# A change to a kernel

A Trainium2 kernel in raw Bass. Each change is traced through the code before it is run; then its result is given, and at the end why.

## The inputs

From the reference program:

~~~python
D_MODEL = 1024
BATCH = 1
SEQ = 512
DEPTH = 2
CHUNK = 64
Q_BLOCK = 128
N_HEADS = 8
QK_NOPE_DIM = 128
QK_ROPE_DIM = 64
V_HEAD_DIM = 128
Q_LORA_RANK = 512
KV_LORA_RANK = 256
ROPE_THETA = 10000.0
MAX_POS_OFFSET = 16384
CONV_WIDTH = 3
D_FF = ((8 * D_MODEL // 3 + 255) // 256) * 256
RMS_EPS = 1e-6
N_MLA_LAYERS = (DEPTH + 1) // 2
N_CONV_LAYERS = DEPTH // 2
MLA_IN_DIM = Q_LORA_RANK + KV_LORA_RANK + QK_ROPE_DIM
kernel_name = "hybrid_mla_shortconv_swiglu_trunk"
_drawn_inputs = setup_inputs
def setup_inputs(seed: int = 0) -> dict:
    key = jax.random.key(seed)
    ks = jax.random.split(key, 24)
    def w(k, shape, fan_in):
        return jax.random.normal(k, shape, jnp.float32) * (fan_in ** -0.5)
    def gain(k, shape):
        return 1.0 + 0.05 * jax.random.normal(k, shape, jnp.float32)
    x = jax.random.normal(ks[0], (BATCH, SEQ, D_MODEL), jnp.float32)
    offset = jax.random.randint(ks[1], (BATCH, 1), 0, MAX_POS_OFFSET, dtype=jnp.int32)
    positions = (offset + jnp.arange(SEQ, dtype=jnp.int32)[None, :]).astype(jnp.int32)
    L_a, L_b = N_MLA_LAYERS, N_CONV_LAYERS
    return {
        "x": x,
        "positions": positions,
        "mla_norm": gain(ks[2], (L_a, D_MODEL)),
        "mla_w_in": w(ks[3], (L_a, D_MODEL, MLA_IN_DIM), D_MODEL),
        "mla_g_cq": gain(ks[4], (L_a, Q_LORA_RANK)),
        "mla_g_ckv": gain(ks[5], (L_a, KV_LORA_RANK)),
        "mla_w_uq": w(ks[6], (L_a, Q_LORA_RANK, N_HEADS * (QK_NOPE_DIM + QK_ROPE_DIM)), Q_LORA_RANK),
        "mla_w_ukv": w(ks[7], (L_a, KV_LORA_RANK, N_HEADS * (QK_NOPE_DIM + V_HEAD_DIM)), KV_LORA_RANK),
        "mla_w_o": w(ks[8], (L_a, N_HEADS * V_HEAD_DIM, D_MODEL), N_HEADS * V_HEAD_DIM),
        "conv_norm": gain(ks[9], (L_b, D_MODEL)),
        "conv_w_in": w(ks[10], (L_b, D_MODEL, 3 * D_MODEL), D_MODEL),
        "conv_w": w(ks[11], (L_b, CONV_WIDTH, D_MODEL), CONV_WIDTH),
        "conv_w_out": w(ks[12], (L_b, D_MODEL, D_MODEL), D_MODEL),
        "ffn_norm": gain(ks[13], (DEPTH, D_MODEL)),
        "ffn_w_gate": w(ks[14], (DEPTH, D_MODEL, D_FF), D_MODEL),
        "ffn_w_up": w(ks[15], (DEPTH, D_MODEL, D_FF), D_MODEL),
        "ffn_w_down": w(ks[16], (DEPTH, D_FF, D_MODEL), D_FF),
        "final_norm": gain(ks[17], (D_MODEL,)),
    }
def setup_inputs(seed=0):
    import zlib
    import numpy as np
    out = dict(_drawn_inputs(seed))
    spreads = {}
    factors = {'mla_norm': 3.256,
     'mla_g_cq': 5.611,
     'mla_g_ckv': 3.639,
     'ffn_norm': 3.196,
     'conv_norm': 4.398}
    for name, (base, spread) in spreads.items():
        noise = np.random.default_rng([zlib.crc32(name.encode()), seed]).standard_normal(out[name].shape)
        drawn = base * np.exp(spread * noise) if base else spread * noise
        out[name] = __import__('jax').numpy.asarray(drawn.astype(out[name].dtype))
    for name, factor in factors.items():
        out[name] = (out[name] * factor).astype(out[name].dtype)
    return out
~~~

## The kernel

This version passes the check below. Parts that the changes do not touch are left out, as marked.

~~~python
from collections import Counter
from contextlib import ExitStack, contextmanager
import math
import numpy as np
import concourse.bass as bass
from concourse import mybir
F32 = mybir.dt.float32
F32R = mybir.dt.float32r
I32 = mybir.dt.int32
ALU = mybir.AluOpType
ACT = mybir.ActivationFunctionType
AX_X = mybir.AxisListType.X
ds = bass.ds
P = 128
SEQ = 512
TOK = SEQ // P
D = 1024
KD = D // P
HEADS, NOPE, ROPE, VDIM = 8, 128, 64, 128
QRANK, KVRANK = 512, 256
KQ, KKV = QRANK // P, KVRANK // P
D_FF = (8 * D // 3 + 255) // 256 * 256
KF = D_FF // P
CONV = 3
EPS = 1e-6
SCALE = 1.0 / math.sqrt(NOPE + ROPE)
HALF = ROPE // 2
SLOT = KD * 2 * P
PAIRS = HEADS // 2
DOWN_K = [range(0, 8), range(8, 16), range(16, KF)]
# ... lines 31 to 40 left out
FREQ, SIGN, HALF_PI, HEAD_MASK = N_VEC, N_VEC + 1, N_VEC + 2, N_VEC + 3
N_COLS = N_VEC + 5
# ... lines 43 to 52 left out
HT = SEQ // 2
BLOCK = K_PAIRS * P
X_B11, X_B12, X_B21, X_B22, X_T1, X_T2, X_T3, X_T4, X_FORMS = range(9)
X_PAIR = X_FORMS * HT
# ... lines 57 to 66 left out
CONV_AT = HEAD_OUT_AT = (INNER_AT, INNER_AT + KD * TILE_BYTES)
SIN_AT, SQ_AT, SOFTMAX_AT = (INNER_AT + (2 * KD + i) * TILE_BYTES for i in range(3))
ARENA = INNER_AT + KF * TILE_BYTES
PI_BELOW = 3.1415925
ROUND = 1.5 * 2.0 ** 23
FIRST_K = ((0, 1), (1, 2), (2, 3), (3, 5), (5, KD))
FIRST_N = 3 * P
FIRST_PIECES = [(int(k0 >= 5), (k0 - 5 * (k0 >= 5)) * FIRST_N, (k1 - 5 * (k0 >= 5)) * FIRST_N) for k0, k1 in FIRST_K]
WARM_UP = 13
MASKED = -float(2.0 ** 93)
Q_BANKS, K_BANKS, V_BANKS, TURNED, HEAD_BANKS = (4, 5, 6), (1, 2), (4, 5), ((7, 0, 7, 0), (7, 0, 6, 0)), (3, 7)
# ... lines 78 to 83 stand in the diff
    rest, parts = 2 * math.pi, []
    for _ in range(2):
        exponent = math.floor(math.log2(rest))
        unit = 2.0 ** (exponent - 11)
        parts.append(math.floor(rest / unit) * unit)
        rest -= parts[-1]
    return parts + [rest]
class Tally:
    def __init__(self):
        self.base, self.here, self.per, self.i = Counter(), Counter(), {}, None
    def add(self, name, k=1):
        self.here[name] += k
        return self.now(name)
# ... lines 97 to 101 left out
    def loop(self, engine, rounds, **per):
        self.base, self.here = self.base + self.here, Counter()
        with engine.Fori(0, rounds) as i:
            self.per, self.i = per, i
            yield i
            assert dict(+self.here) == per, (dict(self.here), per)
        self.base += Counter({k: v * rounds for k, v in per.items()})
        self.here, self.per, self.i = Counter(), {}, None
# ... lines 110 to 115 left out
def build(nc, x, head_in, positions, weights_in, out):
    with ExitStack() as ctx:
        def sb(name, cols, dt=F32):
            return ctx.enter_context(nc.sbuf_tensor(name, [P, cols], dt))
        def sem(name):
            return ctx.enter_context(nc.semaphore(name))
# ... lines 122 to 125 left out
        vec, xT = head[:, 0:N_COLS], head[:, N_COLS:N_COLS + KD * SEQ]
# ... lines 127 to 145 left out
        work = sb("work", 6 * SEQ)
        cos = sb("cos", SEQ)
        rstd = sb("rstd", SEQ)
        acc = sb("acc", SEQ)
        ident, ones = sb("ident", P), sb("ones", P)
        row_max, exp_bias, row_sum, row_inv = (placed(n, SOFTMAX_AT + 32 * i, 8, F32)
                                               for i, n in enumerate(("row_max", "exp_bias", "row_sum", "row_inv")))
        (token_rms, token_sum, x_scale, x_scale2, latent_sum, latent_rms, latent_scale, query_sum, query_scale) = (
            numbers[:, k * TOK:(k + 1) * TOK] for k in range(9))
        eps, act_scratch = numbers[:, 9 * TOK:9 * TOK + 1], numbers[:, 9 * TOK + 1:9 * TOK + 2]
        bank = [ctx.enter_context(nc.psum_tensor(f"bank{b}", [P, SEQ], F32)) for b in range(8)]
        A, MID, HEAD_OUT = (a_hi, a_lo), (mid_hi, mid_lo), (oo_hi, oo_lo)
        CONV_IN, INNER, X = (u_hi, u_lo), (inner_hi, inner_lo), (x_hi, x_lo)
        LATENT = tuple(t[:, CKV:CKV + KKV * SEQ] for t in HEAD_OUT)
        def tile(t, m, n=SEQ):
            return t[:, m * SEQ:m * SEQ + n]
        x_tokens = [work[:, j % 3 * D:(j % 3 + 1) * D] for j in range(TOK)]
        query_squares = [acc[:, :], sq[:, :], work[:, 3 * SEQ:4 * SEQ], work[:, 4 * SEQ:5 * SEQ]]
        def piece(t, i):
            s, c0, c1 = FIRST_PIECES[i]
# ... lines 166 to 171 stand in the diff
        copies = [[t[:, g * HT:(g + 1) * HT] for t in (work[:, 5 * SEQ:6 * SEQ], acc, cos)] for g in range(2)]
        def gate_half(m, half):
            return work[:, (3 + m) * SEQ + half * HT:(3 + m) * SEQ + (half + 1) * HT]
        def gain(name, m):
            return vec[:, ds(m + VEC[name], 1)] if not isinstance(m, int) else vec[:, VEC[name] + m:VEC[name] + m + 1]
        SWAPPED = ((slice(0, ROPE), slice(ROPE, P)), (slice(ROPE, P), slice(0, ROPE)))
        def tap(t, m):
            return vec[:, VEC["conv_w"] + t * KD + m:VEC["conv_w"] + t * KD + m + 1]
# ... lines 180 to 192 left out
        w_split = [sem(f"w_split{s}") for s in range(2)]
        piece_split[3], piece_split[4] = w_split
        chunk_done = [sem(f"chunk_done{s}") for s in range(2)]
        drained = [sem(f"drained{b}") for b in range(8)]
        operand_ready = sem("operand_ready")
# ... lines 198 to 201 left out
        squares_added = sem("squares_added")
        stat_summed = sem("stat_summed")
# ... lines 204 to 207 left out
        tile_summed = sem("tile_summed")
# ... lines 209 to 215 left out
        scores_done = sem("scores_done")
        max_ready = sem("max_ready")
        rotary_done = sem("rotary_done")
        first_query_done = sem("first_query_done")
        inverse_ready = sem("inverse_ready")
        probs_ready = sem("probs_ready")
# ... lines 222 to 228 stand in the diff
        formed = [sem(f"formed{s}") for s in range(2)]
        sums_hi = [sem(f"sums_hi{s}") for s in range(2)]
        sums_split = [sem(f"sums_split{s}") for s in range(2)]
        product_done = {n: sem(f"product{n}_done") for n in (1, 2, 3, 5, 6)}
        product_copied = sem("product_copied")
        x_scaled, x_formed, x_hi_made, x_split = sem("x_scaled"), sem("x_formed"), sem("x_hi_made"), sem("x_split")
        gate_scaled, result_added = sem("gate_scaled"), sem("result_added")
        inner_ready = sem("inner_ready")
        step = sem("step")
# ... lines 238 to 240 left out
        def _(sp):
# ... lines 242 to 245 left out
            def load(s, c, n=SLOT):
                wait(sp, w_split[s], T.add(f"slot{s}") - 1)
# ... lines 248 to 277 left out
            for j in range(TOK - 1):
                sp.wait_ge(left_ready, j + 1)
                sp.wait_ge(right_ready, j + 1)
                sp.dma_start(out[j * P:(j + 1) * P, :], xT[:, j * D:(j + 1) * D]).then_inc(out_stored, 16)
            for half, ready in ((1, right_ready), (0, left_ready)):
                sp.wait_ge(ready, TOK)
                sp.dma_start(out[(TOK - 1) * P:, half * SEQ:(half + 1) * SEQ], y_half(TOK - 1, half)).then_inc(out_stored, 16)
            sp.wait_ge(out_stored, 16 * (TOK + 1))
        @block.gpsimd
        def _(pool):
# ... lines 288 to 290 left out
            def do(instruction):
                instruction.then_inc(own, 1)
                n[0] += 1
                pool.wait_ge(own, n[0])
# ... lines 295 to 297 left out
            def add_query_squares(m):
# ... lines 299 to 301 left out
                pool.tensor_tensor(acc[:, :], acc[:, :], query_squares[m], ALU.add).then_inc(query_squares_added, 1)
# ... lines 303 to 327 left out
        def _(pe):
            T = Tally()
            def open_bank(b):
                wait(pe, drained[b], T.add(f"b{b}") - 1)
            def taken(b):
                pe.wait_ge(drained[b], T.now(f"b{b}"))
            def product(o, lhs, rhs, start, stop):
                pe.matmul(o, lhs[0], rhs[0], start=start, stop=False, skip_group_check=True)
                pe.matmul(o, lhs[0], rhs[1], start=False, stop=False, skip_group_check=True)
                return pe.matmul(o, lhs[1], rhs[0], start=False, stop=stop, skip_group_check=True)
            def slot(s, c0):
                return w_hi[s][:, c0:c0 + P], w_lo[s][:, c0:c0 + P]
            def operand(buf, k):
                if buf is X:
                    c = k // 2 * X_PAIR + k % 2 * SEQ
                    return x_hi[:, c:c + SEQ], x_lo[:, c:c + SEQ]
                return tile(buf[0], k), tile(buf[1], k)
            def chunk(s, banks, buf, ks=range(KD), first=True, last=True, ready=None, n0=0):
                pe.wait_ge(w_split[s], T.add(f"slot{s}"))
                if first:
                    for b in banks:
                        open_bank(b)
                k_tiles(s, banks, buf, ks, first, last, ready, n0).then_inc(chunk_done[s], 1)
            def k_tiles(s, banks, buf, ks, first, last, ready=None, n0=0):
                for n, k in enumerate(ks):
# ... lines 353 to 356 left out
                    for m, b in enumerate(banks):
                        mm = product(bank[b][:, :], slot(s, ((n0 + n) * len(banks) + m) * P), operand(buf, k),
                                     first and n == 0, last and n == len(ks) - 1)
                return mm
            def stat(b, tiles):
                if tiles:
                    pe.wait_ge(squares_added, T.add("added", tiles))
                open_bank(b)
                pe.matmul(bank[b][:, :], ones[:, :], acc[:, :], start=True, stop=True).then_inc(stat_summed, 1)
            def token_stat(b, squares):
                open_bank(b)
                for j in range(TOK):
                    mm = pe.matmul(bank[b][:, j:j + 1], squares[:, j * P:(j + 1) * P], ones[:, 0:1], start=True, stop=True)
                mm.then_inc(stat_summed, 1)
            def spread(b, diagonals):
                open_bank(b)
                for j in range(TOK):
                    pe.wait_ge(token_scales, T.add("scales"))
                    mm = pe.matmul(bank[b][:, j * P:(j + 1) * P], ones[:, :], diagonals[:, j * P:(j + 1) * P], start=True, stop=True)
# ... lines 376 to 384 left out
            for i, (k0, k1) in enumerate(FIRST_K):
                s, c0, _ = FIRST_PIECES[i]
                pe.wait_ge(piece_split[i], 1)
                mm = k_tiles(s, first_banks, A, range(k0, k1), k0 == 0, k1 == KD, 0, n0=c0 // FIRST_N)
# ... lines 389 to 406 left out
            made = KD
            def key(s, h):
                b = K_BANKS[h]
                open_bank(b)
                for k in range(KKV):
                    mm = product(bank[b][:, :], slot(s, (k * 4 + h) * P), operand(LATENT, k), k == 0, k == KKV - 1)
# ... lines 413 to 415 left out
            def query(s, m, latents=None):
                b = Q_BANKS[m]
                open_bank(b)
                for k in range(KQ):
                    if latents is not None:
                        pe.wait_ge(drained[latents[k][0]], latents[k][1])
                    mm = product(bank[b][:, :], slot(s, (k * 3 + m) * P), operand(A, k), k == 0, k == KQ - 1)
# ... lines 423 to 428 left out
            def values(s):
                for j in range(TOK):
# ... lines 431 to 433 left out
                    for k in range(KKV):
                        c = tuple(t[:, k * SEQ + j * P:k * SEQ + (j + 1) * P] for t in LATENT)
                        wv = tuple(t[:, (k * 4 + 2) * P:(k * 4 + 4) * P] for t in (w_hi[s], w_lo[s]))
                        mm = product(bank[b][:, j % 2 * 2 * VDIM:(j % 2 + 1) * 2 * VDIM], c, wv, k == 0, k == KKV - 1)
# ... lines 438 to 456 left out
            def turn(h, tiles):
                for qi in tiles:
# ... lines 459 to 461 left out
                    for j in range(qi + 1):
                        p0 = PROB[h][qi] + j * P
                        tr = pe.transpose(bank[b][:, j * P:(j + 1) * P], work[:, p0:p0 + P], ident[:, :])
                    tr.then_inc(probs_turned, 1)
                return [(TURNED[h][qi], T.now(f"b{TURNED[h][qi]}")) for qi in tiles]
            def heads(turned, values_taken):
                for b, n in values_taken:
                    pe.wait_ge(drained[b], n)
                for h, o in enumerate(HEAD_BANKS):
# ... lines 471 to 473 left out
                    for j in range(TOK):
                        v0, p0, n = VV + (j * 2 + h) * VDIM, PT[h] + j * SEQ, SEQ - j * P
                        mm = product(bank[o][:, j * P:], tuple(t[:, v0:v0 + VDIM] for t in MID),
# ... lines 477 to 493 left out
            with T.loop(pe, PAIRS - 1, slot0=1, slot1=1, rope=1, probs=8, **ROUND_USES):
                values_taken = [(b, T.now(f"b{b}")) for b in V_BANKS]
                scores()
                pe.wait_ge(w_split[0], T.add("slot0"))
# ... lines 498 to 503 left out
                pe.wait_ge(w_split[1], T.add("slot1"))
# ... lines 505 to 511 left out
            def output(s, m, ks):
# ... lines 513 to 515 left out
                for k in ks:
                    mm = product(bank[b][:, :], slot(s, (k * 2 + m) * P), operand(HEAD_OUT, k), k == 0, k == HEADS - 1)
                return mm
            early, half = range(HEADS - 2), (HEADS - 2) // 2
            pe.wait_ge(w_split[0], T.add("slot0"))
# ... lines 521 to 524 left out
            pe.wait_ge(w_split[1], T.add("slot1"))
# ... lines 526 to 535 left out
            output(0, 1, last_two).then_inc(chunk_done[0], 1)
            output(1, 1, early[half:])
            output(1, 0, last_two)
            output(1, 1, last_two).then_inc(chunk_done[1], 1)
            for s in range(2):
                chunk(s, W_O_BANKS[s], HEAD_OUT)
            def winograd(s, b0):
                p, q, r, t = b0, b0 + 1, b0 + 2, b0 + 3
                def block_product(b, weights, block, form, start):
                    for k in range(K_PAIRS):
                        c, n = block * BLOCK + k * P, k * X_PAIR + form * HT
                        mm = product(bank[b][:, 0:HT], tuple(w[:, c:c + P] for w in weights),
                                     tuple(x[:, n:n + HT] for x in X), start and k == 0, k == K_PAIRS - 1)
                    return mm
                blocks, block_sums = (block_hi[s], block_lo[s]), (s_hi[s], s_lo[s])
                pe.wait_ge(w_split[s], T.add(f"slot{s}"))
                for b in range(b0, b0 + 4):
                    open_bank(b)
                block_product(p, blocks, 1, X_B11, True).then_inc(product_done[1], 1)
                pe.wait_ge(sums_split[s], T.add(f"sums{s}"))
                block_product(q, block_sums, 0, X_T1, True).then_inc(product_done[5], 1)
                block_product(r, blocks, 2, X_B21, True).then_inc(product_done[2], 1)
                pe.wait_ge(product_copied, T.add("copied"))
                block_product(p, block_sums, 1, X_T2, False).then_inc(product_done[6], 1)
                pe.wait_ge(product_copied, T.add("copied"))
                block_product(q, block_sums, 2, X_B22, False).then_inc(product_done[3], 1)
# ... lines 562 to 568 stand in the diff
                pe.wait_ge(x_split, T.add("x", 2 * K_PAIRS))
                with T.loop(pe, KF // 2 - 1, slot0=1, slot1=1, sums0=1, sums1=1, copied=6,
# ... lines 571 to 589 stand in the diff
                chunk(c % 2, [2 * (c % 3), 2 * (c % 3) + 1], A, ready=made if c == 0 else None)
                if c == 0:
                    stat(6, KD)
            made += KD
            with T.loop(pe, 2, slot0=1, slot1=1, b0=1, b1=1, b2=1, b3=1):
# ... lines 595 to 617 stand in the diff
            def split(s, n=SLOT):
                k = T.add(f"slot{s}")
                act.wait_ge(raw_loaded[s], (k - 1) * 16)
                act.wait_ge(chunk_done[s], k - 1)
                act.activation(w_hi[s][:, 0:n], raw[s][:, 0:n], ACT.Copy).then_inc(hi_split[s], 1)
            def rms(b, width):
                act.wait_ge(stat_summed, T.add("stat"))
                act.activation(bank[b][:, :], bank[b][:, :], ACT.Sqrt, bias=eps[:, 0:1], scale=1.0 / width).then_inc(rms_done, 1)
            def token_rms_of(b, width):
                act.wait_ge(stat_summed, T.add("stat"))
                act.activation(token_rms[:, :], bank[b][:, 0:TOK], ACT.Sqrt, bias=eps[:, 0:1], scale=1.0 / width).then_inc(drained[b], 1)
            def take(dst, src, scale=1.0):
                act.activation(dst, src, ACT.Copy, scale=scale).then_inc(hi_taken, 1)
            def square(src, dst, ring):
                if ring:
                    wait(act, squares_added, max(0, T.add("added") - ring))
                act.activation(dst, src, ACT.Square).then_inc(squared, 1)
# ... lines 635 to 646 left out
            def idle_sqrt():
                act.activation(act_scratch[:, :], eps[:, :], ACT.Sqrt)
# ... lines 649 to 656 left out
            def token_squares(js):
                for j in js:
                    act.wait_ge(tokens_loaded[j], 16)
                    act.activation(x_tokens[j], x_tokens[j], ACT.Square, accum_out=token_sum[:, j:j + 1]).then_inc(tokens_squared, 1)
            token_squares(range(TOK - 1))
            act.wait_ge(chunk_done[1], 1)
            for b, squares in zip(LATENT_BANKS, (acc, sq)):
                act.activation(squares[:, :], bank[b][:, :], ACT.Square).then_inc(latent_squared, 1)
            token_squares([TOK - 1])
            act.wait_ge(tokens_squared, TOK)
            act.activation(token_rms[:, :], token_sum[:, :], ACT.Sqrt, bias=eps[:, 0:1], scale=1.0 / D).then_inc(rms_done, 1)
            act.wait_ge(drained[7], T.add("b7"))
            act.activation(latent_rms[:, :], latent_sum[:, :], ACT.Sqrt, bias=eps[:, 0:1], scale=1.0 / KVRANK).then_inc(rms_done, 1)
            split(1)
            act.wait_ge(rms_spread, 1)
            act.activation(sq[:, :], bank[7][:, :], ACT.Copy).then_inc(drained[7], 1)
            act.wait_ge(rms_spread, 2)
            act.activation(rstd[:, :], bank[0][:, :], ACT.Copy).then_inc(drained[0], 1)
            act.wait_ge(angles_ready, 1)
            act.activation(sin[:, :], cos[:, :], ACT.Sin, scale=vec[:, SIGN:SIGN + 1]).then_inc(trig_done, 1)
            act.activation(cos[:, :], cos[:, :], ACT.Abs).then_inc(trig_done, 1)
            act.wait_ge(trig_done, 2)
            act.activation(cos[:, :], cos[:, :], ACT.Sin, bias=vec[:, HALF_PI:HALF_PI + 1], scale=-1.0).then_inc(trig_done, 1)
            idle_sqrt()
            for t, b in enumerate(LATENT_BANKS):
                act.wait_ge(drained[b], T.add(f"b{b}"))
# ... lines 683 to 697 left out
            for h in range(2):
                act.activation(tile(a_lo, KQ + KKV + h), tile(work, 2), ACT.Copy,
                               scale=vec[:, HEAD_MASK + h:HEAD_MASK + h + 1]).then_inc(key_ready, 1)
# ... lines 701 to 708 left out
            def queries(s):
                for h in range(2):
                    if h == 0:
                        act.wait_ge(first_query_done, T.add("query"))
                    else:
                        act.wait_ge(chunk_done[s], T.now(f"slot{s}"))
                    take(tile(mid_hi[:, QN:], h), bank[Q_BANKS[h]][:, :])
            def values(s):
                act.wait_ge(chunk_done[s], T.now(f"slot{s}"))
                for h, b in enumerate(V_BANKS):
                    take(tile(mid_hi[:, VV:], h), bank[b][:, :])
            def exps(h):
                for qi in range(TOK):
                    act.wait_ge(max_ready, T.add("max"))
                    k, L = h * TOK + qi, (qi + 1) * P
                    act.activation(work[:, PROB[h][qi]:PROB[h][qi] + L], bank[qi][:, 0:L], ACT.Exp, bias=exp_bias[:, k:k + 1],
                                   scale=query_scale[:, qi:qi + 1], accum_out=row_sum[:, k:k + 1]).then_inc(drained[qi], 1)
            def normalised(h):
                for qi in range(TOK):
                    act.wait_ge(inverse_ready, T.add("inverse"))
                    k, pr = h * TOK + qi, work[:, PROB[h][qi]:PROB[h][qi] + (qi + 1) * P]
                    act.activation(pr, pr, ACT.Copy, scale=row_inv[:, k:k + 1]).then_inc(probs_ready, 1)
# ... lines 731 to 743 left out
            act.wait_ge(drained[7], T.add("b7"))
            act.activation(token_rms[:, :], query_sum[:, :], ACT.Sqrt, bias=eps[:, 0:1], scale=1.0 / QRANK).then_inc(rms_done, 1)
# ... lines 746 to 770 left out
            banks_used(dict(b0=6, b1=2, b2=2, b3=3, b6=1, b7=4))
            def residuals(banks, per, sizes, last=False, norm=None):
                chunks = KD // 2 * per
                for c in range(chunks):
                    pair, s = c // per, c % 2
                    if norm:
                        x_operands(pair, banks[pair % len(banks)], norm, lambda: split(s, sizes[0]))
# ... lines 778 to 785 stand in the diff
            def x_operands(k, banks, norm, split_next):
                buf, half = x_form[k % 2], X_PAIR // 2
                def part_hi(n):
                    cols = slice(k * X_PAIR + n * half, k * X_PAIR + (n + 1) * half)
                    act.activation(x_hi[:, cols], buf[:, n * half:(n + 1) * half], ACT.Copy).then_inc(x_hi_made, 1)
                if k < K_PAIRS - 1:
# ... lines 792 to 794 left out
                for h, b in enumerate(banks):
                    act.wait_ge(drained[b], T.add(f"b{b}"))
                    act.activation(tile(buf, h), tile(xT, 2 * k + h), ACT.Copy, scale=gain(norm, 2 * k + h)).then_inc(x_scaled, 1)
                act.wait_ge(x_scaled, T.add("scaled", 2))
                part_hi(0)
                for h in range(2):
                    square(tile(xT, 2 * k + h), tile(work, 4 + h), 2)
# ... lines 802 to 807 left out
            def silu(m):
                act.wait_ge(gate_scaled, T.add("gated"))
                act.activation(tile(work, 3 + m), tile(work, 3 + m), ACT.Silu).then_inc(silu_done, 1)
            def blocks_hi(s):
                k = T.add(f"slot{s}")
                act.wait_ge(formed[s], T.add(f"formed{s}"))
                act.wait_ge(chunk_done[s], k - 1)
# ... lines 815 to 817 left out
            def copy(g, n):
                b = (GATE_BANK, UP_BANK)[g] + (n == 5)
                act.wait_ge(product_done[n], T.add(f"p{n}"))
                act.activation(copies[g][(1, 5, 6).index(n)], bank[b][:, 0:HT], ACT.Copy).then_inc(product_copied, 1)
            def copy_last(g):
                b = (GATE_BANK, UP_BANK)[g]
                act.wait_ge(drained[b + 2], T.add(f"b{b + 2}"))
                act.wait_ge(chunk_done[g], T.now(f"slot{g}"))
                act.activation(copies[g][0], bank[b][:, 0:HT], ACT.Copy).then_inc(drained[b], 1)
                T.add(f"b{b}")
            def inner_his(ms, ready):
                for m in ms:
                    if m > 1:
                        act.wait_ge(inner_ready, ready + m - 1)
# ... lines 832 to 853 left out
            def ffn(layer):
                idle_sqrt()
                rms(4, D)
                blocks_hi(0)
                sums_hi_of(0)
                act.wait_ge(drained[1], T.add("b1"))
                for m in range(2):
                    act.activation(tile(work, 3 + m), tile(work, 3 + m), ACT.Silu).then_inc(silu_done, 1)
                banks_used(dict(b0=1, b2=1, b3=1, b4=1))
                rest = KF // 2 - 1
                gate(copy_first=True)
                up()
                with T.loop(act, rest - 2, slot0=1, slot1=1, formed0=1, formed1=1, p1=2, p5=2, p6=2, gated=2, b0=1, b2=1, b4=1, b6=1):
                    gate()
                    up()
                gate()
                split(0)
                copy(1, 1)
                copy(1, 5)
                silu(0)
                silu(1)
                ready = layer * (KF - 2)
                inner_his(range(2), ready)
                copy(1, 6)
                inner_his(range(2, HELD), ready)
                copy_last(1)
                inner_his(range(HELD, 12), ready)
                split(1)
                inner_his(range(12, KF), ready)
                banks_used({f"b{b}": rest for g in (GATE_BANK, UP_BANK) for b in (g + 1, g + 3)})
                residuals(DOWN_BANKS, 3, DOWN_AHEAD, layer == 1)
            residuals(W_O_BANKS, 1, [SLOT], norm="ffn_norm0")
            ffn(0)
            for c in range(12):
                if c % 3 == 2:
                    for b in range(2):
                        act.wait_ge(drained[4 + b], T.add(f"b{4 + b}"))
                        act.activation(tile(work, 2 + b), tile(work, 4 + b), ACT.Copy,
                                       scale=tap(CONV - 1, c // 3 * 2 + b)).then_inc(taps_started, 1)
                split(c % 2)
                if c == 0:
                    rms(6, D)
# ... lines 896 to 906 stand in the diff
            def do(instruction):
                instruction.then_inc(step, 1)
                T.add("step")
            def settle():
                v.wait_ge(step, T.now("step"))
            def drain(b, instruction):
                instruction.then_inc(drained[b], 1)
                T.add(f"b{b}")
            def ready(instruction):
                instruction.then_inc(operand_ready, 1)
                T.add("operand")
            def all_ready():
                v.wait_ge(operand_ready, T.now("operand"))
            def landed(*banks):
                for b in banks:
                    v.wait_ge(drained[b], T.now(f"b{b}"))
            def done(s):
                v.wait_ge(chunk_done[s], T.now(f"slot{s}"))
            def split(s, n=SLOT):
                v.wait_ge(hi_split[s], T.add(f"slot{s}") - 1)
                v.tensor_tensor(w_lo[s][:, 0:n], raw[s][:, 0:n], w_hi[s][:, 0:n], ALU.subtract).then_inc(w_split[s], 1)
# ... lines 928 to 936 left out
            def clear_acc():
                wait(v, squares_added, T.now("added"))
                do(v.memset(acc[:, :], 0.0))
                settle()
            def add_squares(buffers):
                for buf in buffers:
                    wait(v, squares_added, T.now("added"))
                    v.wait_ge(squared, T.add("squared"))
                    T.add("added")
                    v.tensor_tensor(acc[:, :], acc[:, :], buf, ALU.add).then_inc(squares_added, 1)
            def inverse_rms(b):
                v.wait_ge(rms_done, T.add("rms"))
                drain(b, v.reciprocal(rstd[:, :], bank[b][:, :]))
                landed(b)
            def scaled(m, b):
                drain(b, v.tensor_tensor(tile(work, m), bank[b][:, :], rstd[:, :], ALU.mult))
# ... lines 953 to 956 left out
            def rotate(dst, tmp, src, b=None):
                do(v.tensor_tensor(dst, src, cos[:, :], ALU.mult))
                for to, of in SWAPPED:
                    part = v.tensor_tensor(tmp[to, :], src[of, :], sin[of, :], ALU.mult)
                    if to.start and b is not None:
                        drain(b, part)
# ... lines 963 to 968 left out
            def diagonals(dst, scale):
                for j in range(TOK):
                    v.tensor_scalar(dst[:, j * P:(j + 1) * P], ident[:, :], scale[:, j:j + 1], None, ALU.mult).then_inc(token_scales, 1)
# ... lines 972 to 975 left out
            v.memset(ones[:, :], 1.0).then_inc(ones_made, 1)
# ... lines 977 to 1143 left out
            def added():
                v.wait_ge(result_added, T.now("result"))
            def next_operands(ms, name):
                added()
                if name:
                    normed(name, ms)
                add_squares([tile(work, 4), tile(work, 5)])
            def x_forms(k):
                buf = x_form[k % 2]
# ... lines 1153 to 1160 left out
            def x_rest_of(k, n):
                half = X_PAIR // 2
# ... lines 1163 to 1165 left out
            def mixer_out(all_banks):
                for c in range(K_PAIRS):
                    banks = all_banks[c % 2]
# ... lines 1169 to 1218 left out
            def top_right(g, dst):
# ... lines 1220 to 1222 left out
                drain(b, v.tensor_tensor(dst(0, 1), bank[b][:, 0:HT], copies[g][2], ALU.add))
            def bottom(g, dst):
                done(g)
                b = (GATE_BANK, UP_BANK)[g]
                v.wait_ge(drained[b], T.add(f"b{b}"))
                do(v.tensor_tensor(dst(1, 1), copies[g][0], copies[g][1], ALU.add))
                drain(b + 3, v.tensor_tensor(dst(1, 0), bank[b + 3][:, 0:HT], copies[g][0], ALU.add))
            def inner_product(f, m, banks):
# ... lines 1231 to 1233 left out
                v.tensor_tensor(t, t, tile(work, 3 + m), ALU.mult).then_inc(inner_ready, 1)
# ... lines 1235 to 1271 left out
            def ffn(name):
                plain_round()
                with T.loop(v, KF // 2 - 2, slot0=1, slot1=1, sums0=1, sums1=1, copied=6, p2=2, p3=2, silu=2,
                            inner=2, step=8, b0=1, b1=1, b2=1, b3=1, b4=1, b5=1, b6=1, b7=1) as i:
                    winograd_round(i * 2 + 2)
                winograd_round(KF - 2, last=True)
                clear_acc()
                inner_rests(range(HELD, 12))
                split(1)
                inner_rests(range(12, KF))
                def weigh(ms):
                    for m in ms:
                        v.tensor_scalar(final_x(m), tile(xT, m), gain("final_norm", m), None, ALU.mult).then_inc(weighted, 1)
                def down_round(m, last):
                    for c in range(6):
                        if c % 3 == 2:
                            pair = c // 3
                            banks, ms = DOWN_BANKS[pair], [m + (2 * pair + k) for k in range(2)]
                            v.wait_ge(tile_summed, T.add("summed"))
                            add_scaled(banks[0], ms[0])
                            if last and pair == 1:
# ... lines 1293 to 1306 stand in the diff
                            v.wait_ge(w_split[c % 2], T.now(f"slot{c % 2}"))
                        if last and c == 2:
                            weigh(range(KD // 2))
                        if last and c == 3:
                            weigh(range(KD // 2, KD - 2))
                if name:
                    with T.loop(v, 2, slot0=3, slot1=3, summed=2, result=4, b4=1, b5=1, b6=1, b7=1, step=4, squared=4, added=4, operand=4) as i:
                        down_round(i * 4, False)
                else:
                    down_round(0, False)
                    down_round(4, True)
            clear_acc()
            mixer_out(W_O_BANKS)
            ffn("conv_norm")
            for c in range(12):
# ... lines 1322 to 1332 left out
                if part == 1:
# ... lines 1334 to 1336 left out
                    settle()
                if part < 2:
                    continue
                for b in range(2):
                    drain(4 + b, v.tensor_tensor(u[b], bank[4 + b][:, :], y[b], ALU.mult))
                landed(0, 1, 4, 5)
                for b in range(2):
                    v.wait_ge(taps_started, m + b + 1)
                    do(v.scalar_tensor_tensor(y[b][:, 1:], u[b][:, 0:SEQ - 1], tap(CONV - 2, m + b), y[b][:, 1:], ALU.mult, ALU.add))
                settle()
                for b in range(2):
                    do(v.scalar_tensor_tensor(y[b][:, 2:], u[b][:, 0:SEQ - 2], tap(CONV - 3, m + b), y[b][:, 2:], ALU.mult, ALU.add))
                settle()
                for b in range(2):
                    do(v.tensor_tensor(B[b], B[b], y[b], ALU.mult))
                settle()
                inner_operands(m, 0)
# ... lines 1354 to 1365 stand in the diff
    a = chunk.reshape(P, K_PAIRS, 2, 2, P)
    return np.concatenate([a[:, :, k, m].reshape(P, -1) for k, m in ((0, 1), (0, 0), (1, 0), (1, 1))], axis=1)
def weight_stream(w):
    def span(c0, n=2 * P):
        return list(range(c0, c0 + n))
    w_in, uq, ukv = w["mla_w_in"][0], w["mla_w_uq"][0], w["mla_w_ukv"][0]
    rotary = QRANK + KVRANK
    first = columns(w_in, span(QRANK) + span(rotary, HALF) * 2 + span(rotary + HALF, HALF) * 2)
    yield first[:, :5 * FIRST_N]
    yield first[:, 5 * FIRST_N:]
    yield columns(w_in, span(0))
    yield columns(w_in, span(2 * P))
    def pair(weight, h, parts):
        return columns(weight, [c for at, n in parts for g in (h, h + 1) for c in span(g * sum(n for _, n in parts) + at, n)])
    queries = [pair(uq, h, ((0, NOPE), (NOPE, HALF), (NOPE + HALF, HALF))) for h in range(0, HEADS, 2)]
    latents = [pair(ukv, h, ((0, NOPE), (NOPE, VDIM))) for h in range(0, HEADS, 2)]
# ... lines 1382 to 1385 left out
    for layer in range(2):
# ... lines 1387 to 1392 left out
        for f in range(KF // 2):
            for part in ("ffn_w_gate", "ffn_w_up"):
                chunk = columns(w[part][layer], span(f * 2 * P))
# ... lines 1396 to 1399 left out
def kernel(**inputs):
# ... lines 1401 to 1403 left out
    chunks = list(weight_stream(w))
    weights = np.zeros((len(chunks), P, SLOT), np.float32)
    for c, chunk in enumerate(chunks):
# ... lines 1407 to 1424 left out
    result = run_bass_kernel_spmd(nc, [arrays], core_ids=[0])
    return result.results[0]["out"][None]
~~~

## The check

Each version is built for the chip and then run in the instruction-level simulator with its race detector on. The run must end, and the outputs must be finite and agree with the reference within bounds. A version can fail by a data race, a semaphore race, a deadlock, NaN or inf, wrong values, a read of memory that it has not written, or a refusal by the build. The simulator fills memory that was never written with NaN and refuses most reads of bytes that still belong to an earlier tile. The race detector takes semaphore waits and drains, with what follows from them, as order. Queue order serves between TensorE's matmuls and transposes, except in the row-tile case below; on another engine it does not order a compute instruction's write after an earlier compute instruction's read, whatever the distance. It also counts as data races, when nothing orders them, two engines on one PSUM bank and 32-partition quadrant, reads included; two matmuls from different row tiles of one tiling mode into one bank and quadrant; and two Pool instructions in which different Q7 cores both read or both write the same 16 partitions, the cores being counted from each operand's start partition. A wait on an engine's compute instruction covers its earlier compute instructions. Most reads of SBUF or PSUM bytes last written under another tensor's name are refused, padding included.

## Change 1, to the kernel above

~~~diff
--- before.py
+++ after.py
@@ -78,6 +78,7 @@
 LATENT_BANKS, KEY_BANK, CQ_BANKS = (4, 5), 6, (1, 2, 0, 3)
 W_O_BANKS, DOWN_BANKS, CONV_OUT_BANKS = ((4, 5), (2, 6)), ((4, 5), (6, 7)), ((0, 1), (2, 3))
 GATE_BANK, UP_BANK = 4, 0
+LEFT_BANKS = (4, 5, 7, 6)
 ROUND_USES = dict(b0=6, b1=3, b2=3, b3=3, b4=2, b5=2, b6=2, b7=4)
 PROB = [[h * 1280 + x for x in (0, 128, 384, 768)] for h in range(2)]
 def two_pi_parts():
@@ -166,6 +167,8 @@
             return t[s][:, c0:c1]
         def final_x(m):
             return raw[m // TOK][:, m % TOK * SEQ:(m % TOK + 1) * SEQ]
+        def half_of(t, h):
+            return t[:, h * HT:(h + 1) * HT]
         def y_half(j, half):
             return xT[:, j * D + half * SEQ:j * D + (half + 1) * SEQ]
         sums = work[:, 0:3 * BLOCK]
@@ -222,7 +225,8 @@
         probs_turned = sem("probs_turned")
         head_done = sem("head_done")
         weighted = sem("weighted")
-        tokens_turned = sem("tokens_turned")
+        half_summed, half_squared = sem("half_summed"), sem("half_squared")
+        right_turned, left_turned = sem("right_turned"), sem("left_turned")
         token_scaled = sem("token_scaled")
         left_ready, right_ready = sem("left_ready"), sem("right_ready")
         out_stored = sem("out_stored")
@@ -562,7 +566,17 @@
                 block_product(t, blocks, 3, X_T4, True)
                 pe.wait_ge(product_copied, T.add("copied"))
                 block_product(p, blocks, 0, X_T3, False).then_inc(chunk_done[s], 1)
-            def ffn(made):
+            def last_chunk(banks, ks):
+                pe.wait_ge(w_split[1], T.add("slot1"))
+                for n, k in enumerate(ks):
+                    mm = product(bank[banks[0]][:, :], slot(1, n * 2 * P), operand(INNER, k), False, k == KF - 1)
+                mm.then_inc(tile_summed, 1)
+                for h in range(2):
+                    for n, k in enumerate(ks):
+                        mm = product(half_of(bank[banks[1]], h), slot(1, (n * 2 + 1) * P),
+                                     tuple(half_of(t, h) for t in operand(INNER, k)), False, k == KF - 1)
+                    mm.then_inc((half_summed, chunk_done[1])[h], 1)
+            def ffn(made, last=False):
                 chunk(0, [0, 1], X, ready=T.now("x"))
                 stat(4, KD)
                 chunk(1, [2, 3], X)
@@ -571,19 +585,28 @@
                             b0=1, b1=1, b2=1, b3=1, b4=1, b5=1, b6=1, b7=1):
                     winograd(0, GATE_BANK)
                     winograd(1, UP_BANK)
-                with T.loop(pe, 2, slot0=3, slot1=3, b4=1, b5=1, b6=1, b7=1):
+                def down_chunk(c):
+                    banks, ks = DOWN_BANKS[c // 3], DOWN_K[c % 3]
+                    if c % 3 < 2:
+                        chunk(c % 2, banks, INNER, ks, c % 3 == 0, False, ready=made if c < 3 else None)
+                    else:
+                        pe.wait_ge(w_split[c % 2], T.add(f"slot{c % 2}"))
+                        for m, b in enumerate(banks):
+                            for n, k in enumerate(ks):
+                                if c < 3 and m == 0:
+                                    pe.wait_ge(operand_ready, made + k + 1)
+                                mm = product(bank[b][:, :], slot(c % 2, (n * 2 + m) * P), operand(INNER, k), False, k == KF - 1)
+                            mm.then_inc((tile_summed, chunk_done[c % 2])[m], 1)
+                if last:
                     for c in range(6):
-                        banks, ks = DOWN_BANKS[c // 3], DOWN_K[c % 3]
-                        if c % 3 < 2:
-                            chunk(c % 2, banks, INNER, ks, c % 3 == 0, False, ready=made if c < 3 else None)
-                        else:
-                            pe.wait_ge(w_split[c % 2], T.add(f"slot{c % 2}"))
-                            for m, b in enumerate(banks):
-                                for n, k in enumerate(ks):
-                                    if c < 3 and m == 0:
-                                        pe.wait_ge(operand_ready, made + k + 1)
-                                    mm = product(bank[b][:, :], slot(c % 2, (n * 2 + m) * P), operand(INNER, k), False, k == KF - 1)
-                                mm.then_inc((tile_summed, chunk_done[c % 2])[m], 1)
+                        down_chunk(c)
+                    for c in range(5):
+                        down_chunk(c)
+                    last_chunk(DOWN_BANKS[1], DOWN_K[2])
+                else:
+                    with T.loop(pe, 2, slot0=3, slot1=3, b4=1, b5=1, b6=1, b7=1):
+                        for c in range(6):
+                            down_chunk(c)
                 return made + KF
             made = ffn(made)
             for c in range(12):
@@ -595,23 +618,41 @@
                 for s in range(2):
                     chunk(s, CONV_OUT_BANKS[s], CONV_IN, ready=made)
             made += KD
-            made = ffn(made)
-            for j in range(TOK):
-                open_bank(j)
-            for m in range(KD // 2, KD):
-                pe.wait_ge(weighted, m + 1)
-                for j in range(TOK):
-                    c = (m - KD // 2) * P
-                    tr = pe.transpose(bank[j][:, c:c + P], final_x(m)[:, j * P:(j + 1) * P], ident[:, :])
-                    if m == KD - 1:
-                        tr.then_inc(tokens_turned, 1)
-            pe.wait_ge(squares_added, T.add("added", KD))
-            token_stat(7, acc)
-            for j in range(TOK):
-                open_bank(TOK + j)
+            made = ffn(made, last=True)
+            def token_sums(h):
+                pe.wait_ge(half_squared, h + 1)
+                for j in range(2 * h, 2 * h + 2):
+                    for squares, first in ((acc, True), (tile(work, 5), False)):
+                        mm = pe.matmul(bank[6][:, j:j + 1], squares[:, j * P:(j + 1) * P], ones[:, 0:1], start=first, stop=not first,
+                                       skip_group_check=True)
+                mm.then_inc(stat_summed, 1)
+            def turn_right(h):
+                for j in range(2 * h, 2 * h + 2):
+                    open_bank(j)
+                for m in range(KD // 2, KD):
+                    pe.wait_ge(weighted, m + 1 + (h if m == KD - 1 else 0))
+                    for j in range(2 * h, 2 * h + 2):
+                        c = (m - KD // 2) * P
+                        tr = pe.transpose(bank[j][:, c:c + P], final_x(m)[:, j * P:(j + 1) * P], ident[:, :])
+                        if m == KD - 1:
+                            tr.then_inc(right_turned, 1)
+            def turn_left(j):
+                b = LEFT_BANKS[j]
+                open_bank(b)
                 for m in range(KD // 2):
-                    tr = pe.transpose(bank[TOK + j][:, m * P:(m + 1) * P], final_x(m)[:, j * P:(j + 1) * P], ident[:, :])
-                tr.then_inc(tokens_turned, 1)
+                    tr = pe.transpose(bank[b][:, m * P:(m + 1) * P], final_x(m)[:, j * P:(j + 1) * P], ident[:, :])
+                tr.then_inc(left_turned, 1)
+            pe.wait_ge(squares_added, T.add("added", KD - 1))
+            open_bank(6)
+            token_sums(0)
+            turn_right(0)
+            turn_left(0)
+            token_sums(1)
+            T.add("b6")
+            turn_left(1)
+            turn_right(1)
+            turn_left(2)
+            turn_left(3)
         @block.scalar
         def _(act):
             T = Tally()
@@ -778,8 +819,12 @@
                         continue
                     if not last or c < chunks - 2:
                         split(s, sizes[c % len(sizes)])
+                    if last and c == chunks // 2:
+                        idle_sqrt()
                     if c % per == per - 1:
                         for h, b in enumerate(banks[pair % len(banks)]):
+                            if last and c == chunks - 1 and h == 1:
+                                break
                             act.wait_ge(result_added, T.add("result"))
                             T.add(f"b{b}")
                             square(tile(xT, 2 * pair + h), tile(work, 4 + h), 2)
@@ -896,11 +941,28 @@
             banks_used(dict(b0=4, b1=4, b2=4, b3=4, b6=1))
             residuals(CONV_OUT_BANKS, 1, [SLOT], norm="ffn_norm1")
             ffn(1)
-            token_rms_of(7, D)
-            act.wait_ge(token_scaled, 1)
-            for j in range(TOK):
-                act.wait_ge(tokens_turned, j + 1)
+            T.add("b7")
+            def half_square(h):
+                act.wait_ge(result_added, T.add("result"))
+                if h == 0:
+                    act.wait_ge(squares_added, T.add("added") - 2)
+                act.activation(half_of(tile(work, 5), h), half_of(tile(xT, KD - 1), h), ACT.Square).then_inc(half_squared, 1)
+            def half_rms(h):
+                act.wait_ge(stat_summed, T.add("stat"))
+                act.activation(token_rms[:, 2 * h:2 * h + 2], bank[6][:, 2 * h:2 * h + 2], ACT.Sqrt, bias=eps[:, 0:1],
+                               scale=1.0 / D).then_inc(drained[6], 1)
+            def right(j):
+                act.wait_ge(token_scaled, j // 2 + 1)
+                act.wait_ge(right_turned, j + 1)
                 act.activation(y_half(j, 1), bank[j][:, :], ACT.Copy, scale=query_scale[:, j:j + 1]).then_inc(right_ready, 1)
+            half_square(0)
+            half_rms(0)
+            half_square(1)
+            right(0)
+            half_rms(1)
+            right(1)
+            right(2)
+            right(3)
         @block.vector
         def _(v):
             T = Tally()
@@ -1293,14 +1355,11 @@
                                 added()
                                 weigh([ms[0]])
                                 add_squares([tile(work, 4)])
+                            if last and pair == 1:
+                                continue
                             done(c % 2)
                             add_scaled(banks[1], ms[1])
-                            if last and pair == 1:
-                                added()
-                                weigh([ms[1]])
-                                add_squares([tile(work, 5)])
-                            else:
-                                next_operands(ms, name)
+                            next_operands(ms, name)
                         if not (last and c >= 4):
                             split(c % 2, DOWN_AHEAD[c])
                         if last and c in (2, 3):
@@ -1354,12 +1413,37 @@
                 split(c % 2)
             mixer_out(CONV_OUT_BANKS)
             ffn(None)
-            v.wait_ge(drained[7], T.add("b7"))
-            v.reciprocal(query_scale[:, :], token_rms[:, :]).then_inc(token_scaled, 1)
-            v.wait_ge(token_scaled, 1)
-            for j in range(TOK):
-                v.wait_ge(tokens_turned, TOK + j + 1)
-                v.tensor_scalar(y_half(j, 0), bank[TOK + j][:, :], query_scale[:, j:j + 1], None, ALU.mult).then_inc(left_ready, 1)
+            def half_result(h):
+                t, x_last = (half_of(tile(buf, m), h) for buf, m in ((work, 1), (xT, KD - 1)))
+                if h == 0:
+                    v.wait_ge(half_summed, 1)
+                else:
+                    done(1)
+                do(v.tensor_tensor(t, half_of(bank[DOWN_BANKS[1][1]], h), half_of(rstd, h), ALU.mult))
+                settle()
+                v.tensor_tensor(x_last, t, x_last, ALU.add).then_inc(result_added, 1)
+                T.add("result")
+            def half_weighed(h):
+                added()
+                v.tensor_scalar(half_of(final_x(KD - 1), h), half_of(tile(xT, KD - 1), h), gain("final_norm", KD - 1), None,
+                                ALU.mult).then_inc(weighted, 1)
+            def token_scale(h):
+                v.wait_ge(drained[6], T.add("b6"))
+                v.reciprocal(query_scale[:, 2 * h:2 * h + 2], token_rms[:, 2 * h:2 * h + 2]).then_inc(token_scaled, 1)
+            def left(j):
+                v.wait_ge(token_scaled, j // 2 + 1)
+                v.wait_ge(left_turned, j + 1)
+                v.tensor_scalar(y_half(j, 0), bank[LEFT_BANKS[j]][:, :], query_scale[:, j:j + 1], None, ALU.mult).then_inc(left_ready, 1)
+            half_result(0)
+            half_weighed(0)
+            half_result(1)
+            token_scale(0)
+            half_weighed(1)
+            left(0)
+            token_scale(1)
+            left(1)
+            left(2)
+            left(3)
 def columns(w, cols):
     return w.reshape(-1, P, w.shape[1])[:, :, cols].transpose(1, 0, 2).reshape(P, -1)
 def block_order(chunk):
~~~

### Trace

1. The hunks in order.
- Constants: `LEFT_BANKS = (4, 5, 7, 6)`.
- Helper `half_of`: 256 columns at `h * HT`.
- Semaphores: `tokens_turned` goes; `half_summed`, `half_squared`, `right_turned`, `left_turned` come.
- TensorE `last_chunk`: bank 6 whole, bank 7 in two column halves; increments `tile_summed`, `half_summed`, `chunk_done[1]`.
- TensorE `ffn`: `down_chunk`, unrolled when `last`.
- TensorE tail: `token_sums` into bank 6, `turn_right` into banks 0 to 3, `turn_left` into banks 4, 5, 7, 6.
- ScalarE `residuals`: an added `idle_sqrt`; the last square is skipped.
- ScalarE tail: `half_square`, `half_rms`, `right`.
- VectorE `down_round`: `continue` for the last pair.
- VectorE tail: `half_result`, `half_weighed`, `token_scale`, `left`.

2. The unrolled down projection. `KF` is 22 and `DOWN_K[2]` is `range(16, 22)`. The last `ffn` issues `down_chunk` 0..5, then 0..4, then `last_chunk(DOWN_BANKS[1], DOWN_K[2])`, standing for c = 5 with slot 1 and banks (6, 7). The slot counts stay at three per slot per round, and banks 4 to 7 are each opened once per round through `chunk` with `first`. The `tile_summed` count is four in all, matching the four VectorE waits. The count agrees with the old loop.

3. Accumulation flags in `last_chunk`. All products pass `False` for start. Bank 7 was started at c = 3 over all 512 columns, so both halves add onto set bits. Weight offsets are `n * 2 * P` and `(n * 2 + 1) * P`, the same as `(n * 2 + m) * P` for m = 0, 1. The arithmetic is unchanged.

4. Who touches bank 7 after `half_summed`? TensorE, h = 0: six products (18 matmuls) into `half_of(bank[7], 0)`, columns 0..255, the last with `then_inc(half_summed, 1)`. TensorE, h = 1: with no wait in between, 18 matmuls into columns 256..511 of bank 7, the last incrementing `chunk_done[1]`. The output covers all 128 partitions, so all four quadrants.

5. VectorE `half_result(0)`: `v.wait_ge(half_summed, 1)`, then `v.tensor_tensor(t, half_of(bank[DOWN_BANKS[1][1]], h), half_of(rstd, h), ALU.mult)`. `DOWN_BANKS[1][1]` is 7, so this reads bank 7, columns 0..255, all partitions. Is that read ordered against the h = 1 matmuls?

6. Order with TensorE first: VectorE would need to have waited for `chunk_done[1]` at its final value. In `down_round(4, True)` at c = 5 the new lines `if last and pair == 1: continue` skip `done(c % 2)`, which in the old code stood before the read of `banks[1]`. The earlier VectorE waits at c = 5 are `tile_summed` (bank 6 matmuls, issued before both halves), the wait in `add_scaled` for VectorE's own increment of `drained[6]`, `added()`, and the `squared` and `squares_added` waits in `add_squares`; the ScalarE square there follows `result_added` of tile 6, which again rests on `tile_summed`. None reaches the h = 1 matmuls. `done(1)` appears only in the `else` branch for h = 1.

7. Order with VectorE first: the h = 1 matmuls would need a wait on something VectorE increments after the read. `last_chunk` holds one wait, `pe.wait_ge(w_split[1], ...)`, at its top. The next TensorE waits (`squares_added`, `open_bank(6)`, `half_squared`) come after `last_chunk` has been issued. So a TensorE write and a VectorE read of bank 7, same quadrants, stand unordered. The Trainium skill, "PSUM — Partial Sum Buffer", states that two engines on one bank and quadrant collide even at disjoint columns, and that guarding must go by bank and quadrant, not by address. The check counts this pair as a data race. It rests on missing waits, not on timing, so it holds on every schedule.

8. Is anything met earlier? The added `idle_sqrt` at c = 6 of 12 writes `act_scratch` from `eps`; the previous write of it is the `idle_sqrt()` at the top of `ffn`, and ScalarE completions waited on in between (for instance through `result_added`, which follows work that waited on ScalarE increments) cover earlier ScalarE instructions. `skip_group_check=True` is set on `product` and on `token_sums`; on the build side, the new operands are fp32 slices with one PSUM input per VectorE instruction. No refusal shows in the printed lines.

9. Can the run stall before the read in step 5? `half_summed` depends only on `w_split[1]` and on the bank openings at c = 0 and c = 3, all counted as before. VectorE reaches `half_result(0)` after `add_squares([tile(work, 4)])`, which needs the ScalarE square of tile 6; that square is still issued, since the `break` fires only at h == 1. The racing instruction is therefore reached.

10. Bank 6 in the tail. `open_bank(6)` waits for the drain by `add_scaled(banks[0], ...)`. `token_sums(0)` writes columns 0 and 1 and increments `stat_summed`; `half_rms(0)` then reads `bank[6][:, 0:2]`. `token_sums(1)` writes columns 2 and 3 after `half_squared >= 2`. ScalarE issues `half_rms(0)` before `half_square(1)`, and a wait on an engine's compute instruction covers its earlier compute instructions, so `pe.wait_ge(half_squared, h + 1)` closes this pair. Each column's group starts and stops before the next start. `turn_left(3)` opens bank 6 after the extra `T.add("b6")`, so it waits for both `half_rms` drains.

11. `weighted` counts: 4 at c = 2, 6 at c = 3, 7 for tile 6, then 8 and 9 from `half_weighed`. `turn_right(0)` waits for 8 at m = 7, `turn_right(1)` for 9. The numbers fit.

12. Bank 7 reopened by `turn_left(2)`. `half_result` uses `do`, not `drain`, so `drained[7]` gets no increment for its last use. TensorE has opened bank 7 once for that use, so `open_bank(7)` waits for a value one above what VectorE supplied, if the earlier counts are level. No printed line in the tail increments `drained[7]`; the old `token_rms_of(7, D)` came after the opening and is gone. That points to a hang at `turn_left(2)`, with `left(2)` and the output stores from j = 2 on behind it. The definition of `wait` and of `add_scaled` is left out. This lies later than step 7 in any run.

13. `y_half` overwrites `xT`: row j covers columns j·1024 onward, so tiles 6 and 7 fall to j = 3, whose `right(3)` waits for `token_scaled >= 2` and `right_turned >= 4`, after `weighted >= 9`. That order holds.

14. Weighing. The first fault is the unordered pair on bank 7: the VectorE read of columns 0..255 after `half_summed` against the TensorE matmuls into columns 256..511, certain on every schedule and reached without a stall. The likely deadlock at `open_bank(7)` in `turn_left(2)` comes after it. The forecast is failure by a data race, a PSUM bank conflict.

Verdict before the run: it fails with a data race (chance of passing: 2 in 100).

### Result

The version failed with a data race.

~~~text
PsumBankConflict: PSUM bank conflict (core 0): DVE READ(bank7) and the earlier PE WRITE(bank7) both use PSUM bank 7, partitions 0-31, and nothing orders them: the earlier instruction is PE instruction #6442 and engine DVE is only synchronized with PE instructions through #6424.
Prior Instruction I-3723 :  PE Matmult out=[dt.float32@bank7_set+256:[[512, 128], [1, 256]]] in=[dt.float32r@inner_hi_59_set+11008:[[11264, 128], [1, 256]], dt.float32r@split1_set+3464:[[4104, 128], [1, 128]]] start_tensor_calc=False stop_tensor_calc=True tile_size=(128, 128) tile_position=(0, 0)  update:S[chunk_done1]++1
Current Instruction I-6285 : DVE TensorTensor wait:S[half_summed]>=1 out=[dt.float32@work_set+512:[[3072, 128], [1, 256]]] in=[dt.float32@bank7_set:[[512, 128], [1, 256]], dt.float32@rstd_set:[[512, 128], [1, 256]]] op=AluOpType.mult  update:S[step]++1
~~~

## Trying a fix

Step 7 found this fault: I-3723 (#6442) ends the 18 right-half matmuls after #6424, the last one `half_summed` covers, while I-6285 reads bank 7. The right half needs its own bank for the last weights; bank 7 needs the drain that step 12 missed.

~~~diff
--- before.py
+++ after.py
@@ -572,8 +572,9 @@
                     mm = product(bank[banks[0]][:, :], slot(1, n * 2 * P), operand(INNER, k), False, k == KF - 1)
                 mm.then_inc(tile_summed, 1)
+                open_bank(banks[2])
                 for h in range(2):
                     for n, k in enumerate(ks):
-                        mm = product(half_of(bank[banks[1]], h), slot(1, (n * 2 + 1) * P),
-                                     tuple(half_of(t, h) for t in operand(INNER, k)), False, k == KF - 1)
+                        mm = product(half_of(bank[banks[1 + h]], h), slot(1, (n * 2 + 1) * P),
+                                     tuple(half_of(t, h) for t in operand(INNER, k)), h == 1 and n == 0, k == KF - 1)
                     mm.then_inc((half_summed, chunk_done[1])[h], 1)
             def ffn(made, last=False):
@@ -586,8 +587,8 @@
                     winograd(0, GATE_BANK)
                     winograd(1, UP_BANK)
-                def down_chunk(c):
+                def down_chunk(c, stop=False):
                     banks, ks = DOWN_BANKS[c // 3], DOWN_K[c % 3]
                     if c % 3 < 2:
-                        chunk(c % 2, banks, INNER, ks, c % 3 == 0, False, ready=made if c < 3 else None)
+                        chunk(c % 2, banks, INNER, ks, c % 3 == 0, stop, ready=made if c < 3 else None)
                     else:
                         pe.wait_ge(w_split[c % 2], T.add(f"slot{c % 2}"))
@@ -602,6 +603,6 @@
                         down_chunk(c)
                     for c in range(5):
-                        down_chunk(c)
-                    last_chunk(DOWN_BANKS[1], DOWN_K[2])
+                        down_chunk(c, c == 4)
+                    last_chunk(DOWN_BANKS[1] + DOWN_BANKS[0][1:], DOWN_K[2])
                 else:
                     with T.loop(pe, 2, slot0=3, slot1=3, b4=1, b5=1, b6=1, b7=1):
@@ -1417,9 +1418,14 @@
                 t, x_last = (half_of(tile(buf, m), h) for buf, m in ((work, 1), (xT, KD - 1)))
                 if h == 0:
+                    b = DOWN_BANKS[1][1]
                     v.wait_ge(half_summed, 1)
+                    drain(b, v.tensor_tensor(tile(work, 1), bank[b][:, :], rstd[:, :], ALU.mult))
                 else:
+                    b = DOWN_BANKS[0][1]
+                    do(v.tensor_tensor(x_last, t, x_last, ALU.add))
+                    settle()
                     done(1)
-                do(v.tensor_tensor(t, half_of(bank[DOWN_BANKS[1][1]], h), half_of(rstd, h), ALU.mult))
-                settle()
+                    drain(b, v.tensor_tensor(t, half_of(bank[b], h), half_of(rstd, h), ALU.mult))
+                landed(b)
                 v.tensor_tensor(x_last, t, x_last, ALU.add).then_inc(result_added, 1)
                 T.add("result")
~~~

Bank 7 takes no write after `half_summed`; its right partial and bank 5's last products are scaled and added separately. One new opening of bank 5 meets one new drain, and bank 7 regains its drain for `turn_left(2)`. The risks are VectorE's count for bank 5, resting partly on left-out lines, and a later fault in the untried tail. These are smaller than the evidence for passing. Chance of passing: 80 in 100.

The patched version passed the check.

The pass confirms the order on bank 7, the left-out tallies for bank 5 and a tail that ends; the patched version was not run on a chip. The patch cures the fault and keeps the early left half, for one more VectorE add. "Bank 7 takes no write after `half_summed`" is false: `turn_left(2)` writes it, after its drain. The `stop` at `c == 4` and the drain of bank 7 were not tested alone.

## Why change 1 failed

The rule comes from the Trainium skill, "PSUM — Partial Sum Buffer": two engines on one bank and quadrant collide even at disjoint columns. Before the change, `done(c % 2)` stood ahead of `add_scaled(banks[1], ms[1])`; the new `continue` skips it.

On a chip, an overlap in time would raise `PSUM_COLLISION` (status 1004) with mostly wrong reads, by the skill page; not run.

The likely second fault, never run, has its own rule: each opening of a bank after the first needs, for the use before, the increments of its `drained` semaphore that TensorE's tally counts: one, or two for bank 6 after `token_sums`.

The trace in hindsight. The forecast was right, by the right cause. Steps 5 to 7 decided it; step 4 gives the 18 matmuls.

Step 9 is false in "depends only on `w_split[1]` and on the bank openings at c = 0 and c = 3": TensorE also waits on `w_split[0]` at c = 0, 2, 4 and on `operand_ready` at c < 3. The result settles that the read is reached and that the build refuses nothing (step 8).

Steps 6, 8, 10 and 12 rested on left-out lines (`add_scaled`, `wait`). Step 8 is false in calling all the new operands fp32 slices: the message shows both inputs of the half matmul I-3723 as float32r. The hang of step 12 was never run, since the patched version already holds the missing drain. Step 13 checked only tile 7; tile 6 is overwritten by `left(3)`.

To carry over. When a matmul result is split into column halves so that another engine can read the first half early, check whether TensorE still writes the same bank and quadrant after the semaphore that the reader waits on. If it does, those writes must go to another bank or other quadrants, or TensorE must wait for the read before it makes them, or the reader must wait for the last of them.
